# A change to a kernel

A Trainium2 kernel in Tile for eight cores. Each change is traced through the code before it is run; then its result is given, and at the end why.

## The inputs

From the reference program:

~~~python
D_MODEL = 1024
BATCH = 1
SEQ = 512
DEPTH = 1
D_CONV = 512
CONV_GROUPS = 8
CONV_WIDTH = 3
HG_HEADS = 4
HG_KD = 128
HG_VD = 128
D_HG = HG_HEADS * HG_KD
D_MIX = D_CONV + D_HG
D_IN = 3 * D_CONV + 4 * D_HG
CHUNK = 32
PEER_HEADS = 8
N_KEYS = 128
N_EXPERTS = N_KEYS * N_KEYS
D_QUERY = 256
HALF_Q = D_QUERY // 2
PEER_TOPK = 16
TOKEN_BLOCK = 128
EPS = 1e-6
kernel_name = "hymba_conv_hgrn2_peer_block"
_drawn_inputs = setup_float32
def setup_float32(seed: int = 0) -> dict:
    key = jax.random.key(0)
    ks = jax.random.split(key, 16)
    f32 = jnp.float32
    nrm = lambda k, shp: jax.random.normal(k, shp, f32)
    return {
        "x": nrm(ks[0], (BATCH, SEQ, D_MODEL)),
        "norm_mix": 1.0 + 0.02 * nrm(ks[1], (DEPTH, D_MODEL)),
        "w_in": nrm(ks[2], (DEPTH, D_MODEL, D_IN)) * D_MODEL ** -0.5,
        "conv_w": nrm(ks[3], (DEPTH, CONV_WIDTH, D_CONV)) * CONV_WIDTH ** -0.5,
        "conv_gain": 1.0 + 0.02 * nrm(ks[4], (DEPTH, D_CONV)),
        "hg_lb_logits": 0.1 * nrm(ks[5], (DEPTH + 1, D_HG)),
        "hg_gain": 1.0 + 0.02 * nrm(ks[6], (DEPTH, HG_VD)),
        "w_out": nrm(ks[7], (DEPTH, D_MIX, D_MODEL)) * D_MIX ** -0.5,
        "norm_ffn": 1.0 + 0.02 * nrm(ks[8], (DEPTH, D_MODEL)),
        "peer_wq": nrm(ks[9], (DEPTH, D_MODEL, PEER_HEADS * D_QUERY)) * D_MODEL ** -0.5,
        "peer_keys": nrm(ks[10], (DEPTH, PEER_HEADS, 2, N_KEYS, HALF_Q)) * HALF_Q ** -0.5,
        "peer_u": nrm(ks[11], (DEPTH, N_EXPERTS, D_MODEL)) * D_MODEL ** -0.5,
        "peer_v": nrm(ks[12], (DEPTH, N_EXPERTS, D_MODEL)) * PEER_HEADS ** -0.5,
        "norm_f": 1.0 + 0.02 * nrm(ks[13], (D_MODEL,)),
    }
def setup_float32(seed=0):
    import zlib
    import numpy as np
    out = dict(_drawn_inputs(seed))
    spreads = {}
    factors = {'conv_gain': 8.456,
     'hg_lb_logits': 5.408,
     'hg_gain': 12.493,
     'norm_ffn': 8.644,
     'norm_f': 7.547}
    for name, (base, spread) in spreads.items():
        noise = np.random.default_rng([zlib.crc32(name.encode()), seed]).standard_normal(out[name].shape)
        drawn = base * np.exp(spread * noise) if base else spread * noise
        out[name] = __import__('jax').numpy.asarray(drawn.astype(out[name].dtype))
    for name, factor in factors.items():
        out[name] = (out[name] * factor).astype(out[name].dtype)
    return out
def setup_inputs():
    return {k: jnp.asarray(v).astype(jnp.bfloat16) for k, v in setup_float32(0).items()}
~~~

## The kernel

This version passes the check below.

~~~python
from contextlib import ExitStack
from concourse import mybir
import concourse.bass as bass
BF = mybir.dt.bfloat16
F32 = mybir.dt.float32
U32 = mybir.dt.uint32
U16 = mybir.dt.uint16
U8 = mybir.dt.uint8
AF = mybir.ActivationFunctionType
OP = mybir.AluOpType
EPS = 1e-6
G8 = [list(range(8))]
ALL = ("core_a", "core_b", "hbm")
def input_shard_spec():
    return {
        "conv_w": (None, None, ALL),
        "conv_gain": (None, ALL),
        "hg_lb_logits": (None, ("core_a", "core_b")),
        "hg_gain": (None, "hbm"),
        "peer_wq": (None, None, ALL),
        "peer_keys": (None, ALL, None, None, None),
        "peer_u": (None, ALL, None),
        "peer_v": (None, ALL, None),
    }
NB = 1
QS = 128.0 ** -0.5
TB = 512 // NB
TO = 64 // NB
ND = 128 // TO
DW = 1024 // ND
NJ = DW // 128
NT = TB // 128
NC = TB // 32
GB = 4 // NB
CB = [(0, 1, 16), (1, 1, 8), (2, 2, 5), (4, 4, 3), (8, 8, 1)]
NCAND = sum(na * nb for _, na, nb in CB)
def kernel(tc, ins, outs):
    nc = tc.nc
    with ExitStack() as st:
        body(st, tc, nc, ins, outs)
def body(st, tc, nc, ins, outs):
    cst = st.enter_context(tc.sbuf_pool(name="cst", bufs=1))
    wk = st.enter_context(tc.sbuf_pool(name="wk", bufs=1))
    mstack = ExitStack()
    mp = mstack.enter_context(tc.sbuf_pool(name="mp", bufs=1))
    ps = st.enter_context(tc.psum_pool(name="ps", bufs=1))
    dr = st.enter_context(tc.tile_pool(name="dr", bufs=1, space=bass.MemoryType.DRAM))
    def bank(name, k, dt=F32):
        return ps.tile([128, 512 if dt == F32 else 1024], dt, name=name, tag=f"k{k}", bufs=1)
    def after(later, *earlier):
        for e in earlier:
            tc.add_manual_dep(later.ins, e.ins.name, mybir.DependencyInfo(mybir.DependencyClass.NoSync, mybir.DependencyReason.DATA), reason="order")
        return later
    class InOrder:
        def __init__(self, eng):
            self.eng, self.last = eng, None
        def __getattr__(self, name):
            fn = getattr(self.eng, name)
            def call(*a, **k):
                got = fn(*a, **k)
                if self.last is not None:
                    after(got, self.last)
                self.last = got
                return got
            return call
    ve, ac, pe = InOrder(nc.vector), InOrder(nc.scalar), InOrder(nc.tensor)
    prm = cst.tile([24, 128], BF, name="prm")
    ve.memset(prm[:], 0.0)
    ac.preload_act_table_set("sigmoid_and_others")
    wz = cst.tile([128, 512], BF, name="wz")
    ve.memset(wz[:], 0.0)
    pz = bank("pz", 4)
    for _ in range(5):
        pe.matmul(pz[:], lhsT=wz[:, 0:128], rhs=wz[:], start=True, stop=True)
    def coll(o, i, op=None, stream=None, **kw):
        red = "reduce" in kw
        with tc.collective(replica_groups=G8, shared_outs=[o], shared_ins=[i] if red else [], sems=1, stream=stream) as cc:
            if red:
                kw["op"] = op
            inc = cc.remote_dma_broadcast_einops(o, i, remote_sem=cc.sems[0], **kw)
            cc.wait_inc(cc.sems[0], inc, acquire=[o], acquire_for_writing=[i] if red else [])
    gp = InOrder(nc.gpsimd)
    idn = cst.tile([128, 128], BF, name="idn")
    gp.memset(idn[:], 0.0)
    gp.affine_select(idn[:], idn[:], pattern=[[-1, 128]], compare_op=OP.not_equal, fill=1.0, base=0, channel_multiplier=1)
    x_in = ins["x"][0]
    xt = mp.tile([128, 4, 1024], BF, name="xt")
    for t in range(4):
        nc.sync.dma_start(out=xt[:, t], in_=x_in[t * 128:(t + 1) * 128, :])
    nc.scalar.dma_start(out=prm[0:8, :], in_=ins["norm_mix"][0].rearrange("(a b) -> a b", b=128))
    nc.scalar.dma_start(out=prm[8:16, :], in_=ins["norm_ffn"][0].rearrange("(a b) -> a b", b=128))
    nc.scalar.dma_start(out=prm[16:19, 0:64], in_=ins["conv_w"][0])
    gp.dma_start(out=prm[20:22, :], in_=ins["hg_lb_logits"][:, :])
    gp.dma_start(out=prm[19:20, 0:64], in_=ins["conv_gain"][:, :])
    gp.dma_start(out=prm[22:23, 64:128], in_=ins["hg_gain"][:, :])
    pid = nc.sync.partition_id()
    hid = pid // 2
    wt = mp.tile([128, 8, 576], BF, name="wt")
    wr = ins["w_in"][0].rearrange("(k p) c -> p k c", p=128)
    for dst, off, n, idx in ((0, 2048, 128, hid), (256, 512, 64, pid), (320, 2560, 64, pid), (128, 1536, 128, hid),
                             (384, 0, 64, pid), (448, 3072, 64, pid), (512, 1024, 64, pid)):
        nc.sync.dma_start(out=wt[:, :, dst:dst + n], in_=wr[:, :, bass.ds(idx * n + off, n)])
    wq = mp.tile([128, 8, 256], BF, name="wq")
    nc.sync.dma_start(out=wq[:], in_=ins["peer_wq"][0].rearrange("(k p) c -> p k c", p=128))
    kys = mp.tile([128, 2, 128], BF, name="kys")
    nc.sync.dma_start(out=kys[:], in_=ins["peer_keys"][0, 0].rearrange("t n d -> n t d"))
    vs = wk.tile([128, 16, 1024], BF, name="vs")
    u_src = ins["peer_u"][0].rearrange("(i e) d -> e i d", e=128)
    v_src = ins["peer_v"][0].rearrange("(i e) d -> e i d", e=128)
    nc.sync.dma_start(out=vs[:, 0:4], in_=u_src[:, 0:4])
    xown = mp.tile([128, DW], BF, name="xown")
    for d in range(ND):
        nc.sync.dma_start(out=xown[d * TO:(d + 1) * TO, :], in_=x_in[bass.ds(pid * TO, TO), d * DW:(d + 1) * DW])
    wo = mp.tile([128, 8, 1024], BF, name="wo")
    for hf in range(2):
        nc.sync.dma_start(out=wo[hf * 64:(hf + 1) * 64],
                          in_=ins["w_out"][0, hf * 512:(hf + 1) * 512].rearrange("(r p) d -> p r d", p=64))
    gf = cst.tile([64, 256], BF, name="gf")
    nc.sync.dma_start(out=vs[:, 4:6], in_=u_src[:, 4:6])
    for h in range(2):
        nc.sync.dma_start(out=gf[h * 32:(h + 1) * 32], in_=ins["norm_f"].rearrange("(f h c) -> h f c", f=2, h=2)[h]
                          .unsqueeze(0).to_broadcast([16, 2, 256]))
    mhalf = cst.tile([128, 4], F32, name="mhalf")
    gp.memset(mhalf[:], -0.5)
    epst = cst.tile([128, 1], F32, name="epst")
    gp.memset(epst[:], EPS)
    def early_constants():
        rmask = cst.tile([128, 16, 32], F32, name="rmask")
        gp.memset(rmask[:], 1.0)
        gp.memset(rmask[:, :, 0:1], 0.0)
        mask4 = cst.tile([128, 4], BF, name="mask4")
        gp.memset(mask4[:], 1.0)
        gp.affine_select(mask4[:], mask4[:], pattern=[[-32, 4]], compare_op=OP.is_ge, fill=0.0, base=0, channel_multiplier=1)
        gp.affine_select(mask4[:], mask4[:], pattern=[[32, 4]], compare_op=OP.is_ge, fill=0.0, base=31, channel_multiplier=-1)
        return rmask, mask4
    def late_constants():
        ones = cst.tile([128, 64], BF, name="ones")
        gp.memset(ones[:], 1.0)
        cmask = cst.tile([128, 128], BF, name="cmask")
        gp.memset(cmask[:], 1.0)
        gp.affine_select(cmask[:], cmask[:], pattern=[[1, 128]], compare_op=OP.is_ge, fill=0.0, base=0, channel_multiplier=-1)
        for j in range(1, 4):
            gp.affine_select(cmask[:, j * 32:(j + 1) * 32], cmask[:, j * 32:(j + 1) * 32], pattern=[[0, 32]],
                             compare_op=OP.is_ge, fill=0.0, base=-32 * j, channel_multiplier=1)
        return ones, cmask
    def last_constants():
        pairm = cst.tile([128, ND, TO], F32, name="pairm")
        gp.memset(pairm[:], 0.0)
        for k in range(ND):
            gp.affine_select(pairm[:], pairm[:], pattern=[[0, ND], [-1, TO]], compare_op=OP.not_equal, fill=1.0,
                             base=-TO * k, channel_multiplier=1)
        pair8 = cst.tile([64, 2, 16, 2], F32, name="pair8")
        gp.memset(pair8[:], 0.0)
        for h in range(2):
            for f in range(2):
                gp.affine_select(pair8[:], pair8[:], pattern=[[0, 2], [-2, 16], [0, 2]], compare_op=OP.not_equal, fill=1.0,
                                 base=-32 * h - f, channel_multiplier=1)
        return pairm, pair8
    ht = mp.tile([128, 8, TB], BF, name="ht")
    ss = mp.tile([128, NT + 1], F32, name="ss")
    ms = mp.tile([128, NT], F32, name="ms")
    rs = mp.tile([128, NT], F32, name="rs")
    rsp = mp.tile([128, 2, NT], BF, name="rsp")
    msp = mp.tile([128, 2, NT], BF, name="msp")
    def sumsq(t, lo, hi, eng, acc):
        junk = mp.tile([128, 1024], BF, name="junk", bufs=2)
        if eng is ac:
            ac.activation(junk[:, lo:hi], xt[:, t, lo:hi], AF.Square, accum_out=acc)
        else:
            ve.scalar_tensor_tensor(junk[:, lo:hi], xt[:, t, lo:hi], 1.0, xt[:, t, lo:hi], op0=OP.mult, op1=OP.mult, accum_out=acc)
    tps = [bank("tp", k2, BF) for k2 in range(4)]
    pp = bank("pp", 7, BF)
    for t in range(NT):
        for k in range(8):
            o0 = k % 2 * 512 + t * 128
            pe.transpose(tps[k // 2][:, o0:o0 + 128], xt[:, t, k * 128:(k + 1) * 128], idn[:])
        if t == 2:
            pe.transpose(pp[:, 0:24], prm[:], idn[0:24, 0:24])
    sumsq(0, 0, 1024, ac, ss[:, 0:1])
    sumsq(1, 0, 1024, ve, ss[:, 1:2])
    sumsq(2, 0, 1024, ac, ss[:, 2:3])
    sumsq(3, 0, 512, ve, ss[:, 3:4])
    prc = cst.tile([128, 24], F32, name="prc")
    ve.tensor_copy(prc[:], pp[:, 0:24])
    sumsq(3, 512, 1024, ac, ss[:, 4:5])
    gp.tensor_scalar(ms[:, 0:3], ss[:, 0:3], 1.0 / 1024, EPS, op0=OP.mult, op1=OP.add)
    gp.tensor_tensor(rs[:, 0:3], ms[:, 0:3], mhalf[:, 0:3], op=OP.pow)
    gp.tensor_tensor(ss[:, 3:4], ss[:, 3:4], ss[:, 4:5], op=OP.add)
    gp.tensor_scalar(ms[:, 3:4], ss[:, 3:4], 1.0 / 1024, EPS, op0=OP.mult, op1=OP.add)
    gp.tensor_tensor(rs[:, 3:4], ms[:, 3:4], mhalf[:, 3:4], op=OP.pow)
    for k in (0, 2, 1, 3, 4, 6, 5, 7):
        src = tps[k // 2][:, k % 2 * 512:(k % 2 + 1) * 512]
        if k in (2, 3, 6):
            ac.activation(ht[:, k], src, AF.Copy, scale=prc[:, k:k + 1])
        else:
            ve.tensor_scalar(ht[:, k], src, prc[:, k:k + 1], None, op0=OP.mult)
    ve.tensor_copy(rsp[:, 0], rs[:])
    ve.tensor_sub(rsp[:, 1], rs[:], rsp[:, 0])
    lbd = cst.tile([128, 3], F32, name="lbd")
    ve.tensor_sub(lbd[:, 1:2], prc[:, 20:21], prc[:, 21:22])
    ac.activation(lbd[:, 0:1], lbd[:, 1:2], AF.Sigmoid)
    ve.tensor_scalar(lbd[:, 1:2], lbd[:, 0:1], -1.0, 1.0, op0=OP.mult, op1=OP.add)
    ve.tensor_scalar(lbd[:, 2:3], lbd[:, 0:1], -1.0, None, op0=OP.add)
    rmask, mask4 = early_constants()
    dg = cst.tile([128, 3, 64], BF, name="dg")
    gp.memset(dg[64:128], 0.0)
    uu = mp.tile([128, TB + 2], BF, name="uu")
    gp.memset(uu[64:128], 0.0)
    gp.memset(uu[0:64, 0:2], 0.0)
    for j in range(3):
        gp.tensor_scalar(dg[0:64, j], idn[0:64, 0:64], prc[0:64, 16 + j:17 + j], None, op0=OP.mult)
    gp.tensor_scalar(ms[:], ms[:], 64 * EPS, None, op0=OP.mult)
    gp.tensor_copy(msp[:, 0], ms[:])
    gp.tensor_sub(msp[:, 1], ms[:], msp[:, 0])
    hgs = cst.tile([128, 1], F32, name="hgs")
    gp.tensor_scalar(hgs[:], prc[:, 22:23], QS, None, op0=OP.mult)
    mh = wk.tile([128, 8, 256], BF, name="mh")
    wqT = mp.tile([128, 2, 8, 128], BF, name="wqT")
    kyT = mp.tile([128, 2, 128], BF, name="kyT")
    def evac(eng, out, in_):
        if eng is ac:
            ac.activation(out, in_, AF.Copy)
        else:
            ve.tensor_copy(out, in_)
    tqs = {}
    def wq_turn(p, k_, k0=0, k1=8):
        if k0 == 0:
            tqs[p] = bank("tq", k_, BF)
        for k in range(k0, k1):
            pe.transpose(tqs[p][:, k * 128:(k + 1) * 128], wq[:, k, p * 128:(p + 1) * 128], idn[:])
    def wq_keep(p, eng):
        evac(eng, wqT[:, p].rearrange("p a b -> p (a b)"), tqs[p][:])
    tks = []
    def prep_ky(k_):
        tp = bank("tky", k_, BF)
        tks.append(tp)
        for p in range(2):
            pe.transpose(tp[:, p * 128:(p + 1) * 128], kys[:, p], idn[:])
    def keep_ky(eng):
        evac(eng, kyT[:].rearrange("p a b -> p (a b)"), tks[0][:, 0:256])
    pms = {}
    def mh_mul(k, k_):
        pm = pms[k] = bank("pm", k_)
        for kk in range(2):
            for p in range(2):
                o0 = kk * 256 + p * 128
                pe.matmul(pm[:, o0:o0 + 128], lhsT=wqT[:, p, k + kk], rhs=kyT[:, p], start=True, stop=True)
    def mh_keep(k, eng):
        evac(eng, mh[:, k:k + 2].rearrange("p a b -> p (a b)"), pms[k][:])
    ut = wk.tile([128, 16, 8, 128], BF, name="ut")
    hold = []
    tus = {}
    def u_turn(i, k_, k0=0, k1=8):
        if k0 == 0:
            tus[i] = bank("tu", k_, BF)
        for k in range(k0, k1):
            pe.transpose(tus[i][:, k * 128:(k + 1) * 128], vs[:, i, k * 128:(k + 1) * 128], idn[:])
    def u_keep(i, eng):
        evac(eng, ut[:, i].rearrange("p a b -> p (a b)"), tus[i][:])
    def proj_part(p, c0, m, k0, k1):
        for k in range(k0, k1):
            pe.matmul(p[0:m, 0:TB], lhsT=wt[:, k, c0:c0 + m], rhs=ht[:, k], start=(k == 0), stop=(k == 7))
    def proj(c0, m, name, tag):
        p = bank(name, tag)
        for k in range(8):
            pe.matmul(p[0:m, 0:TB], lhsT=wt[:, k, c0:c0 + m], rhs=ht[:, k], start=(k == 0), stop=(k == 7))
        return p
    def spread(p, m, terms):
        for t in range(NT):
            for c in range(2):
                pe.matmul(p[0:m, t * 128:(t + 1) * 128], lhsT=terms[:, c, t:t + 1].to_broadcast([128, m]), rhs=idn[:],
                          start=(c == 0), stop=(c == 1))
    pf = bank("pf", 4)
    proj_part(pf, 0, 128, 0, 7)
    prs = bank("prs", 6)
    spread(prs, 128, rsp)
    proj_part(pf, 0, 128, 7, 8)
    rsb = mp.tile([128, TB], F32, name="rsb")
    ac.activation(rsb[:], prs[:, 0:TB], AF.Copy)
    sf = mp.tile([128, TB], F32, name="sf")
    H2 = [slice(0, 256), slice(256, 512)]
    for z in H2:
        ve.tensor_mul(sf[:, z], pf[:, z], rsb[:, z])
    rq = mp.tile([128, TB], F32, name="rq")
    ac.activation(rq[0:64], prs[0:64, 0:TB], AF.Square)
    ac.activation(rq[64:128], prs[64:128, 0:TB], AF.Copy)
    for z in H2:
        ac.activation(sf[:, z], sf[:, z], AF.Sigmoid)
    ac.preload_act_table_set("natural_log_exp_and_others")
    kh = mp.tile([128, TB], F32, name="kh")
    ve.tensor_scalar(kh[:], sf[:], lbd[:, 2:3], lbd[:, 1:2], op0=OP.mult, op1=OP.add)
    lf = mp.tile([128, TB], F32, name="lf")
    for z in H2:
        ac.activation(lf[:, z], sf[:, z], AF.Ln, bias=lbd[:, 0:1], scale=lbd[:, 1:2])
    phv = proj(256, 128, "phv", 7)
    vT = mp.tile([128, TB], BF, name="vT")
    ve.tensor_mul(vT[:], phv[:, 0:TB], rq[:])
    gc = mp.tile([128, TB], F32, name="gc")
    for z in H2:
        ve.tensor_tensor_scan(gc[:, z], rmask[:].rearrange("p a b -> p (a b)")[:, z], lf[:, z], 0.0, op0=OP.mult, op1=OP.add)
    pcc, pg = bank("pcc", 6), bank("pg", 4)
    def proj_cg(k0, k1):
        for k in range(k0, k1):
            for p, z in ((pcc, 0), (pg, 64)):
                pe.matmul(p[z:z + 64, 0:TB], lhsT=wt[:, k, 384 + z:448 + z], rhs=ht[:, k], start=(k == 0), stop=(k == 7))
    proj_cg(0, 4)
    tv = bank("tv", 0, BF)
    for t in range(NT):
        pe.transpose(tv[:, t * 64:(t + 1) * 64], vT[64:128, t * 128:(t + 1) * 128], idn[64:128, 64:128])
    proj_cg(4, 8)
    vn = mp.tile([128, NT, 64], BF, name="vn")
    ac.activation(vn[:].rearrange("p a b -> p (a b)"), tv[:, 0:NT * 64], AF.Copy)
    em = mp.tile([128, TB], F32, name="em")
    for z in H2:
        ac.activation(em[:, z], gc[:, z], AF.Exp, scale=-1.0)
    eg = mp.tile([128, TB], F32, name="eg")
    ac.activation(eg[:], gc[:], AF.Exp)
    ac.preload_act_table_set("silu_and_others")
    vb = mp.tile([128, NT, 4, 64], BF, name="vb")
    dec = mp.tile([128, 32, NC], F32, name="dec")
    gp.memset(dec[:, :, 0:1], 0.0)
    pay = mp.tile([128, 8, 2, TO], BF, name="pay")
    gp.memset(pay[0:64, :, 1], 0.0)
    for t in range(NT):
        gp.tensor_tensor(vb[:, t], vn[:, t].unsqueeze(1).to_broadcast([128, 4, 64]),
                         mask4[:].unsqueeze(2).to_broadcast([128, 4, 64]), op=OP.mult)
    gp.tensor_copy(dec[:, :, 1:NC], eg[:].rearrange("p (n c) -> p n c", c=32)[:, 0:NC - 1, 31:32]
                   .rearrange("p n o -> p o n").to_broadcast([128, 32, NC - 1]))
    kd = mp.tile([128, TB], BF, name="kd")
    for z in H2:
        ve.tensor_mul(kd[:, z], kh[:, z], em[:, z])
    ve.tensor_mul(uu[0:64, 2:], vT[0:64], pcc[0:64, 0:TB])
    pq = bank("pq", 5)
    proj_part(pq, 128, 128, 0, 7)
    tk = bank("tk", 1, BF)
    for t in range(NT):
        pe.transpose(tk[:, t * 128:(t + 1) * 128], kd[:, t * 128:(t + 1) * 128], idn[:])
    proj_part(pq, 128, 128, 7, 8)
    pb, pc = bank("pb", 0), bank("pc", 7)
    def proj_b(k0, k1):
        for k in range(k0, k1):
            pe.matmul(pb[64:128, 0:TB], lhsT=wt[:, k, 512:576], rhs=ht[:, k], start=(k == 0), stop=(k == 7))
            if k >= 5:
                j = k - 5
                pe.matmul(pc[0:64, 0:TB], lhsT=dg[:, j], rhs=uu[:, j:j + TB], start=(j == 0), stop=(j == 2))
    proj_b(0, 2)
    sg = mp.tile([128, TB], F32, name="sg")
    ve.tensor_mul(sg[64:128], pg[64:128, 0:TB], rsb[64:128])
    ac.activation(sg[64:128], sg[64:128], AF.Silu)
    kn = mp.tile([128, NT, 128], BF, name="kn")
    for z in range(2):
        ve.tensor_copy(kn[:, 2 * z:2 * z + 2].rearrange("p a b -> p (a b)"), tk[:, H2[z]])
    sst = mp.tile([128, 64, NC], BF, name="sst")
    ssc = mp.tile([128, NC, 64], BF, name="ssc")
    kvp, kvs = [], []
    for v2 in range(2):
        kv = bank("kv", 2 + v2)
        kvs.append(kv[:, 0:32 * NC].rearrange("p (v n) -> p n v", n=NC))
        ve.memset(kvs[v2][:, 0], 0.0)
        kvp.append(kv)
    for v2 in range(2):
        for t in range(NT):
            n = 4 if t < NT - 1 else 3
            pe.matmul(kvs[v2][:, 1 + 4 * t:1 + 4 * t + n], lhsT=kn[:, t], rhs=vb[:, t, 0:n, v2 * 32:(v2 + 1) * 32],
                      start=True, stop=True, skip_group_check=True)
    sq = mp.tile([128, TB], F32, name="sq")
    ve.tensor_mul(sq[:], pq[:, 0:TB], rsb[:])
    ac.activation(sq[:], sq[:], AF.Silu)
    ac.preload_act_table_set("natural_log_exp_and_others")
    proj_b(2, 8)
    qd = mp.tile([128, TB], BF, name="qd")
    ones, cmask = late_constants()
    gp.tensor_mul(qd[:], sq[:], eg[:])
    def state_scan(v2):
        ve.tensor_tensor_scan(sst[:, v2 * 32:(v2 + 1) * 32].rearrange("p v n -> p (v n)"), kvp[v2][:, 0:32 * NC],
                              dec[:].rearrange("p v n -> p (v n)"), 0.0, op0=OP.add, op1=OP.mult)
    def state_turn(eng, lo, hi):
        o, i = ssc[:, :, lo:hi].rearrange("p n v -> p v n"), sst[:, lo:hi]
        if eng is ac:
            ac.activation(o, i, AF.Copy)
        else:
            eng.tensor_copy(o, i)
    state_scan(0)
    state_turn(gp, 0, 16)
    pairm, pair8 = last_constants()
    pa = bank("pa", 4)
    for t in range(NT):
        pe.matmul(pa[:, t * 128:(t + 1) * 128], lhsT=kd[:, t * 128:(t + 1) * 128],
                  rhs=qd[:, t * 128:(t + 1) * 128], start=True, stop=True)
    wq_turn(0, 1)
    state_scan(1)
    cs = mp.tile([128, TB], F32, name="cs")
    ac.activation(cs[64:128], pc[0:64, 0:TB], AF.Copy)
    state_turn(ac, 16, 64)
    yy = mp.tile([64, TB], F32, name="yy")
    ve.tensor_mul(yy[:], pb[64:128, 0:TB], cs[64:128])
    y2 = mp.tile([64, TB], BF, name="y2")
    ac.activation(y2[:], yy[:], AF.Square)
    at = mp.tile([128, NT, 128], BF, name="at")
    ve.tensor_tensor(at[:], pa[:, 0:TB].rearrange("p (a b) -> p a b", b=128),
                     cmask[:].unsqueeze(1).to_broadcast([128, NT, 128]), op=OP.mult)
    wq_keep(0, ve)
    po = bank("po", 5)
    psy = bank("psy", 6)
    for t in range(NT):
        for c in range(2):
            pe.matmul(psy[0:64, t * 128:(t + 1) * 128], lhsT=msp[:, c, t:t + 1].to_broadcast([128, 64]), rhs=idn[:],
                      start=(t == 0 and c == 0), stop=False, skip_group_check=True)
    for n in range(NC):
        pe.matmul(po[64:128, n * 32:(n + 1) * 32], lhsT=ssc[:, n], rhs=qd[:, n * 32:(n + 1) * 32],
                  start=(n == 0), stop=False, skip_group_check=True)
    pe.matmul(psy[0:64, 0:TB], lhsT=ones[0:64], rhs=y2[:], start=False, stop=True, skip_group_check=True)
    for t in range(NT):
        pe.matmul(po[64:128, t * 128:(t + 1) * 128], lhsT=vn[:, t], rhs=at[:, t], start=False, stop=(t == NT - 1),
                  skip_group_check=True)
    ry = mp.tile([64, TB], F32, name="ry")
    ac.activation(ry[:], psy[0:64, 0:TB], AF.Ln, scale=1.0 / 64)
    o2 = mp.tile([128, TB], BF, name="o2")
    def head_out(z):
        ve.scalar_tensor_tensor(pay[64:128, z * 4:z * 4 + 4, 0], po[64:128, z * 256:z * 256 + 256].rearrange("p (s t) -> p s t", s=4),
                                hgs[64:128], sg[64:128, z * 256:z * 256 + 256].rearrange("p (s t) -> p s t", s=4),
                                op0=OP.mult, op1=OP.mult)
    def head_sq(z):
        ac.activation(o2[64:128, z * 256:z * 256 + 256], po[64:128, z * 256:z * 256 + 256], AF.Square, scale=QS)
    head_out(1)
    head_sq(0)
    head_sq(1)
    u_turn(0, 3)
    wq_turn(1, 2, 0, 4)
    head_out(0)
    ac.activation(ry[:], ry[:], AF.Exp, scale=-0.5)
    pss = bank("pss", 0)
    pe.matmul(pss[64:128, 0:TB], lhsT=ones[64:128], rhs=o2[64:128], start=True, stop=True)
    ve.scalar_tensor_tensor(pay[0:64, :, 0], yy[:].rearrange("p (s t) -> p s t", s=8), prc[0:64, 19:20],
                            ry[:].rearrange("p (s t) -> p s t", s=8), op0=OP.mult, op1=OP.mult)
    ac.activation(pay[64:128, :, 1], pss[64:128, 0:TB].rearrange("p (s t) -> p s t", s=8), AF.Copy)
    ve.tensor_copy(vs[:, 6:16:2, 0:1], pay[:, 0:5, 0, 0:1])
    for lo in range(6, 16, 2):
        nc.sync.dma_start(out=vs[:, lo:lo + 2], in_=u_src[:, lo:lo + 2])
    mr = mp.tile([128, 8, 2, TO], BF, name="mr")
    coll(mr[:].rearrange("p r c t -> p r (c t)"), pay[:].rearrange("p s c t -> p s (c t)"), stream="a", rearrange="R p S f -> S p R f")
    wq_turn(1, 2, 4, 8)
    prep_ky(1)
    u_turn(1, 7)
    u_turn(2, 6)
    u_turn(3, 4)
    u_keep(0, ac)
    wq_keep(1, ve)
    keep_ky(ve)
    u_keep(1, ac)
    mh_mul(0, 0)
    mh_mul(2, 2)
    u_turn(4, 1)
    u_turn(5, 3)
    s2 = mp.tile([128, 4, TO], F32, name="s2")
    mv = mr[64:128].rearrange("p (h e) c t -> p h e c t", e=2)
    ve.tensor_add(s2[64:128], mv[:, :, 0, 1], mv[:, :, 1, 1])
    ac.activation(s2[64:128], s2[64:128], AF.Ln, bias=epst[64:128], scale=1.0 / 128)
    ac.activation(s2[64:128], s2[64:128], AF.Exp, scale=-0.5)
    u_keep(2, ve)
    mx = mp.tile([128, 8, TO], BF, name="mx")
    gp.tensor_copy(mx[0:64], mr[0:64, :, 0])
    for e in range(2):
        ve.tensor_mul(mx[64:128].rearrange("p (h e) t -> p h e t", e=2)[:, :, e], mv[:, :, e, 0], s2[64:128])
    u_keep(3, ac)
    px = bank("px", 5)
    for r in (0, 2, 4, 6, 1, 3, 5, 7):
        for d in range(ND):
            pe.matmul(px[d * TO:(d + 1) * TO, 0:DW], lhsT=mx[:, r], rhs=wo[:, r, d * DW:(d + 1) * DW],
                      start=(r == 0), stop=(r == 7))
    mh_keep(0, ve)
    mh_keep(2, ve)
    u_keep(4, ve)
    u_keep(5, ac)
    u_turn(6, 7)
    u_turn(7, 6)
    x1 = mp.tile([128, DW], F32, name="x1")
    s1 = mp.tile([128, 2], F32, name="s1")
    junk = mp.tile([128, 1024], BF, name="junk", bufs=2)
    hv2 = [slice(z * (DW // 2), (z + 1) * (DW // 2)) for z in range(2)]
    for z in range(2):
        ve.tensor_add(x1[:, hv2[z]], xown[:, hv2[z]], px[:, hv2[z]])
        if z == 0:
            ac.activation(junk[:, hv2[z]], x1[:, hv2[z]], AF.Square, accum_out=s1[:, z:z + 1])
        else:
            ve.scalar_tensor_tensor(junk[:, hv2[z]], x1[:, hv2[z]], 1.0, x1[:, hv2[z]], op0=OP.mult, op1=OP.mult,
                                    accum_out=s1[:, z:z + 1])
    pr = bank("pr", 5)
    for z in range(2):
        pe.matmul(pr[:, 0:1], lhsT=pairm[:].rearrange("p a b -> p (a b)"), rhs=s1[:, z:z + 1], start=(z == 0), stop=(z == 1))
    u_turn(8, 1)
    mh_mul(4, 2)
    u_keep(6, ve)
    u_keep(7, ve)
    r1 = mp.tile([128, 1], F32, name="r1")
    ac.activation(r1[:], pr[:, 0:1], AF.Ln, bias=epst[:], scale=1.0 / 1024)
    ac.activation(r1[:], r1[:], AF.Exp, scale=-0.5)
    u_keep(8, ac)
    h2 = mp.tile([128, DW], BF, name="h2")
    ZJ = [(0, 1), (1, 1), (2, 2)]
    KS = [[d * NJ + j0 + j for d in range(ND) for j in range(nj)] for j0, nj in ZJ]
    hx = []
    for z, (j0, nj) in enumerate(ZJ):
        zc = slice(j0 * 128, (j0 + nj) * 128)
        ve.tensor_scalar(h2[:, zc], x1[:, zc], r1[:], None, op0=OP.mult)
        if z < 2:
            pt = bank("pt", (4, 0)[z], BF)
        o0 = 256 if z == 2 else 0
        for j in range(nj):
            pe.transpose(pt[:, o0 + j * 128:o0 + (j + 1) * 128], h2[:, (j0 + j) * 128:(j0 + j + 1) * 128], idn[:])
        hx.append(pt[:, o0:o0 + nj * 128])
    hap = []
    for z, (j0, nj) in enumerate(ZJ):
        hs = mp.tile([128, 2 * nj, TO], BF, name=f"hs{z}")
        ve.tensor_tensor(hs[:].rearrange("p (d j) t -> p j d t", j=nj),
                         hx[z].rearrange("p (j d t) -> p j d t", d=ND, j=nj),
                         prc[:, 8:16].rearrange("p (d j) -> p j d", j=NJ)[:, j0:j0 + nj].unsqueeze(3)
                         .to_broadcast([128, nj, ND, TO]), op=OP.mult)
        hz = wk.tile([128, 8, 2 * nj, TO], BF, name=f"ha{z}")
        coll(hz[:].rearrange("p r k t -> p r (k t)"), hs[:].rearrange("p k t -> p (k t)"), stream=f"b{z}", repeat="R p f -> S p R f")
        hap.append(hz)
    pus = {}
    def upart(i, z):
        if z == 0:
            pus[i] = bank("pu", 7 if i == 2 else (5, 4)[i % 2])
        nz = len(KS[z])
        for n in range(nz):
            pe.matmul(pus[i][:, 0:TB].rearrange("p (g r t) -> p g r t", g=GB, r=8), lhsT=ut[:, i, KS[z][n]],
                      rhs=hap[z][:, :, n].rearrange("p r (g t) -> p g r t", g=GB), start=(z == 0 and n == 0),
                      stop=(z == 2 and n == nz - 1))
        if z == 2:
            ac.activation(ag[:, i], pus[i][:, 0:TB], AF.Gelu)
    xd = dr.tile([TO, 1024], F32, name="xd")
    for d in range(ND):
        nc.sync.dma_start(out=xd[:, d * DW:(d + 1) * DW], in_=x1[d * TO:(d + 1) * TO, :])
    xf = wk.tile([64, GB, 256], F32, name="xf")
    for h in range(2):
        nc.sync.dma_start(out=xf[h * 32:(h + 1) * 32, 0:GB - 1],
                          in_=xd[:].rearrange("(g t) (f h c) -> h (t f) g c", g=GB, f=2, h=2)[h, :, 0:GB - 1])
    nc.sync.dma_start(out=xf[:, GB - 1], in_=xd[:].rearrange("(g t) (q c) -> g (t q) c", g=GB, q=4)[GB - 1])
    gq = wk.tile([64, 256], BF, name="gq")
    nc.sync.dma_start(out=gq[:], in_=ins["norm_f"].rearrange("(q c) -> q c", q=4).unsqueeze(0).to_broadcast([16, 4, 256]))
    mh_mul(6, 3)
    u_turn(9, 7)
    u_turn(10, 6)
    u_turn(11, 1)
    u_keep(9, ac)
    u_keep(10, ac)
    ac.preload_act_table_set("gelu_and_others")
    mh_keep(4, ve)
    mh_keep(6, ve)
    u_keep(11, ve)
    upart(0, 0)
    upart(1, 0)
    upart(2, 0)
    mstack.close()
    w2 = st.enter_context(tc.sbuf_pool(name="w2", bufs=2, reuse_waits="tile"))
    pair4 = w2.tile([64, 16, 4], F32, name="pair4", bufs=1)
    pick = w2.tile([128, 4, 16, 4], BF, name="pick", bufs=1)
    iox = w2.tile([128, 128, 16], BF, name="iox", bufs=1)
    gp.iota(iox[:], [[1, 128], [0, 16]], base=0, channel_multiplier=0, allow_small_or_imprecise_dtypes=True)
    def tail_constants():
        gp.memset(pair4[:], 0.0)
        for q in range(4):
            gp.affine_select(pair4[:], pair4[:], pattern=[[-4, 16], [0, 4]], compare_op=OP.not_equal, fill=1.0,
                             base=-q, channel_multiplier=1)
        gp.memset(pick[:], 0.0)
        for q in range(4):
            for r in range(8):
                gp.affine_select(pick[:, q, :, q], pick[:, q, :, q], pattern=[[-1, 16]], compare_op=OP.not_equal, fill=1.0,
                                 base=-16 * r, channel_multiplier=1)
    R = [dict() for _ in range(GB)]
    def score(g):
        sc = bank("sc", (0, 3, 6, 2)[g])
        hg = w2.tile([128, 8, 8, 16], BF, name="hg", bufs=4)
        ks = [k for z in range(3) for k in KS[z]]
        for z, (j0, nj) in enumerate(ZJ):
            (ve if g < 2 else gp).tensor_copy(hg[:, 2 * j0:2 * (j0 + nj)], hap[z][:, :, :, g * 16:(g + 1) * 16]
                                              .rearrange("p r k t -> p k r t"))
        for n in range(8):
            pe.matmul(sc[:, 0:256], lhsT=hg[:, n].rearrange("p r t -> p (r t)"), rhs=mh[:, ks[n]],
                      start=(n == 0), stop=(n == 7))
        R[g]["sc"] = sc
    def route1(g):
        sc = R[g]["sc"]
        tv = w2.tile([128, 2, 16], F32, name="tv")
        ti = w2.tile([128, 2, 16], U32, name="ti")
        sc2 = w2.tile([128, 2, 128], F32, name="sc2")
        tf = w2.tile([128, 2, 16], F32, name="tf")
        cd = w2.tile([128, NCAND], F32, name="cd")
        code = w2.tile([128, NCAND, 2], U16, name="code")
        m16 = w2.tile([128, 16], F32, name="m16")
        cd2 = w2.tile([128, NCAND], F32, name="cd2")
        nm = w2.tile([128, 1], F32, name="nm")
        th = w2.tile([128, NCAND], F32, name="th")
        R[g].update(cd=cd, code=code, m16=m16, th=th, nm=nm)
        s = [sc[:, p * 128:(p + 1) * 128] for p in range(2)]
        for p in range(2):
            yield ve.max(tv[:, p, 0:8], s[p])
        for p in range(2):
            yield ve.match_replace(sc2[:, p], tv[:, p, 0:8], s[p], -3e38)
            yield ve.max_index(ti[:, p, 0:8], tv[:, p, 0:8], s[p])
        for p in range(2):
            yield ve.max(tv[:, p, 8:16], sc2[:, p])
        o0 = 0
        for a0, na, nb in CB:
            n = na * nb
            shp = [128, na, nb]
            ca = tv[:, 0, a0:a0 + na].unsqueeze(2).to_broadcast(shp)
            cb_ = tv[:, 1, 0:nb].unsqueeze(1).to_broadcast(shp)
            yield ve.tensor_tensor(cd[:, o0:o0 + n].rearrange("p (a b) -> p a b", b=nb), ca, cb_, op=OP.add)
            o0 += n
        yield ve.max_index(ti[:, 0, 8:16], tv[:, 0, 8:16], sc2[:, 0])
        yield ve.max(m16[:, 0:8], cd[:])
        yield ve.max_index(ti[:, 1, 8:16], tv[:, 1, 8:16], sc2[:, 1])
        yield ve.tensor_scalar(nm[:], m16[:, 0:1], -0.5, None, op0=OP.mult)
        yield ve.match_replace(cd2[:], m16[:, 0:8], cd[:], -3e38)
        yield ve.tensor_scalar(tf[:, 0], ti[:, 0], 256.0, None, op0=OP.mult)
        yield ve.tensor_copy(tf[:, 1], ti[:, 1])
        yield ve.max(m16[:, 8:16], cd2[:])
        o0 = 0
        for a0, na, nb in CB:
            n = na * nb
            shp = [128, na, nb]
            ia = tf[:, 0, a0:a0 + na].unsqueeze(2).to_broadcast(shp)
            ib = tf[:, 1, 0:nb].unsqueeze(1).to_broadcast(shp)
            yield ve.tensor_tensor(code[:, o0:o0 + n, 0].rearrange("p (a b) -> p a b", b=nb), ia, ib, op=OP.add)
            o0 += n
    def route_tanh(g):
        ac.activation(R[g]["th"][:], R[g]["cd"][:], AF.Tanh, bias=R[g]["nm"][:], scale=0.5)
    def route2(g):
        cd, code, m16, th = (R[g][n] for n in ("cd", "code", "m16", "th"))
        dn = w2.tile([128, NCAND], F32, name="dn")
        zz = w2.tile([128, 1], F32, name="zz")
        sel = w2.tile([128, 16], F32, name="sel")
        cf2 = w2.tile([128, NCAND], F32, name="cf2")
        lst = w2.tile([128, 3, 16], BF, name="lst")
        R[g]["lst"] = lst
        yield ve.tensor_scalar(dn[:], th[:], -1.0, 1.0, op0=OP.mult, op1=OP.add)
        yield ve.reciprocal(dn[:], dn[:])
        yield ve.scalar_tensor_tensor(th[:], th[:], 1.0, dn[:], op0=OP.add, op1=OP.mult)
        yield ve.scalar_tensor_tensor(code[:, :, 1].bitcast(BF), cd[:], m16[:, 15:16], th[:], op0=OP.is_ge, op1=OP.mult, accum_out=zz[:])
        cf = code[:].rearrange("p a b -> p (a b)").bitcast(F32)
        yield ve.max(sel[:, 0:8], cf)
        yield ve.reciprocal(zz[:], zz[:])
        yield ve.match_replace(cf2[:], sel[:, 0:8], cf, 0.0)
        yield ve.max(sel[:, 8:16], cf2[:])
        sb8 = sel[:].bitcast(U8).rearrange("p (k c) -> p k c", c=4)
        yield ve.tensor_copy(lst[:, 0], sb8[:, :, 1])
        yield ve.tensor_copy(lst[:, 1], sb8[:, :, 0])
        yield ve.tensor_scalar(lst[:, 2], sel[:].bitcast(BF).rearrange("p (k c) -> p k c", c=2)[:, :, 1], zz[:], None, op0=OP.mult)
    def weave(*gens):
        gens = list(gens)
        while gens:
            gens = [x for x in gens if next(x, None) is not None]
    def send_list(g):
        lst = R[g]["lst"]
        tp = bank("tl", 7 if g % 2 else 1, BF)
        for c in range(3):
            pe.transpose(tp[0:16, c * 128:(c + 1) * 128], lst[:, c], idn[:])
        ls = w2.tile([16, 8, 3, 16], BF, name="ls")
        ac.activation(ls[:].rearrange("k s c t -> k c s t"), tp[0:16, 0:384].rearrange("k (c s t) -> k c s t", c=3, s=8), AF.Copy)
        lr = w2.tile([128, 3, 16], BF, name="lr")
        coll(lr[:].rearrange("p c t -> p (c t)"), ls[:].rearrange("k s c t -> k s (c t)"), stream="l", rearrange="R k S f -> S (R k) f")
        R[g]["lr"] = lr
    def route3(g):
        lr = R[g]["lr"]
        e1 = w2.tile([128, 128, 16], BF, name="e1")
        e2 = w2.tile([128, 128, 16], BF, name="e2")
        shp = [128, 128, 16]
        ve.tensor_tensor(e2[:], iox[:], lr[:, 1].unsqueeze(1).to_broadcast(shp), op=OP.is_equal)
        ve.tensor_tensor(e1[:], iox[:], lr[:, 0].unsqueeze(1).to_broadcast(shp), op=OP.is_equal)
        (nc.gpsimd if g < 2 else ve).tensor_tensor(e1[:], e1[:], lr[:, 2].unsqueeze(1).to_broadcast(shp), op=OP.mult)
        R[g]["e"] = (e1, e2)
    def weights(g, t4):
        e1, e2 = R[g]["e"]
        if t4 == 0:
            R[g]["wtl"] = w2.tile([128, 8, 16, 16], BF, name="wtl")
        wtl = R[g]["wtl"]
        pw = bank("pw", 3 if t4 % 2 else 0)
        for tt in range(4):
            t = t4 * 4 + tt
            pe.matmul(pw[:, tt * 128:(tt + 1) * 128], lhsT=e2[:, :, t], rhs=e1[:, :, t], start=True, stop=True)
        ac.activation(wtl[:].rearrange("p s i t -> p (s i) t")[:, :, t4 * 4:(t4 + 1) * 4].rearrange("p i t -> p t i"),
                      pw[:].rearrange("p (t i) -> p t i", t=4), AF.Copy)
        if t4 < 3:
            return
        wr_ = w2.tile([128, 8, 16, 16], BF, name="wr_", bufs=4)
        coll(wr_[:].rearrange("p r i t -> p r (i t)"), wtl[:].rearrange("p s i t -> p s (i t)"), stream="w", rearrange="R p S f -> S p R f")
        R[g]["w"] = wr_
    ag = w2.tile([128, 16, TB], BF, name="ag", bufs=1)
    def upass(i):
        for z in range(3):
            upart(i, z)
    def weigh(g, lo, hi):
        if lo == 0:
            R[g]["wv"] = w2.tile([128, 16, 8, 16], BF, name="wv")
        ve.tensor_tensor(R[g]["wv"][:, lo:hi], ag[:, lo:hi, g * 128:(g + 1) * 128].rearrange("p i (r t) -> p i r t", r=8),
                         R[g]["w"][:, :, lo:hi].rearrange("p r i t -> p i r t"), op=OP.mult)
    def vpass(g, h, middle=None):
        wv = R[g]["wv"]
        if h == 0:
            R[g]["yb"] = w2.tile([128, 1024], BF, name="yb")
            R[g]["yr"] = w2.tile([64, 256], BF, name="yr")
        yb, yr = R[g]["yb"], R[g]["yr"]
        def product(py, cols, n):
            for i in range(16):
                pe.matmul(py, lhsT=wv[:, i].rearrange("p r t -> p (r t)"),
                          rhs=vs[:, i].rearrange("p (f h c) -> p h f c", f=2, h=2)[:, h, cols], start=(i == 0), stop=(i == 15))
                if i == n and middle:
                    middle()
        if g == GB - 1 and h == 1:
            for f in range(2):
                py = bank("py", (7, 3)[f])
                product(py[:, 0:256], f, 99)
                evac(ac if f == 0 else ve, yb[:, 512 + f * 256:768 + f * 256], py[:, 0:256])
                hand_over(yb[:, 512 + f * 256:768 + f * 256], f"b{f}")
                if f == 0 and middle:
                    middle()
            return
        py = bank("py", 6 + h)
        product(py[:].rearrange("p (f c) -> p f c", f=2), slice(0, 2), 5)
        evac(ac if h == 0 else ve, yb[:, h * 512:(h + 1) * 512], py[:])
        if g == GB - 1:
            hand_over(yb[:, 0:512], "a")
        else:
            coll(yr[h * 32:(h + 1) * 32], yb[:, h * 512:(h + 1) * 512], op=OP.add, stream=f"r{h}",
                 reduce="R (S p) (f c) -> S (p f) c", sizes={"S": 8, "f": 2})
    parts = []
    def hand_over(src, stream):
        z = w2.tile([128, src.shape[1]], BF, name=f"z{len(parts)}", bufs=1)
        coll(z[:], src, stream=stream, rearrange="R (S p) c -> S (R p) c", sizes={"S": 8})
        parts.append(z)
    def last_final():
        g = GB - 1
        terms = [(idn[0:64, 0:64], xs[:, c]) for c in range(2)]
        cols = [(0, 0), (0, 256), (1, 0), (2, 0)]
        for q, (n, c0) in zip((0, 2, 1, 3), cols):
            terms.append((pick[:, q].rearrange("p a b -> p (a b)"), parts[n][:, c0:c0 + 256]))
        px = bank("px", 1)
        for n, (w, r) in enumerate(terms):
            pe.matmul(px[0:64, 0:256], lhsT=w, rhs=r, start=(n == 0), stop=(n == len(terms) - 1))
        jk = w2.tile([64, 256], F32, name="jk")
        sx = w2.tile([64, 1], F32, name="sx")
        ac.activation(jk[:], px[0:64, 0:256], AF.Square, accum_out=sx[:])
        pr = bank("pr", 4)
        pe.matmul(pr[0:64, 0:1], lhsT=pair4[:].rearrange("p a b -> p (a b)"), rhs=sx[:], start=True, stop=True)
        rx = w2.tile([64, 1], F32, name="rx")
        ac.activation(rx[:], pr[0:64, 0:1], AF.Ln, bias=epst[0:64], scale=1.0 / 1024)
        ac.activation(rx[:], rx[:], AF.Exp, scale=-0.5)
        of = w2.tile([64, 256], BF, name="of")
        ve.scalar_tensor_tensor(of[:], px[0:64, 0:256], rx[:], gq[:], op0=OP.mult, op1=OP.mult)
        oa = w2.tile([64, 8, 256], BF, name="oa")
        dst = outs[0][0].rearrange("(r j t) (q c) -> j (t q) r c", r=8, j=GB, q=4)[g]
        for z in range(2):
            zp = slice(z * 32, (z + 1) * 32)
            coll(oa[zp], of[zp], stream=("g1", "a")[z], repeat="R p f -> S p R f")
            (nc.sync if z == 0 else nc.scalar).dma_start(out=dst[zp], in_=oa[zp])
    def final(g):
        xo = w2.tile([64, 256], F32, name="xo")
        jk = w2.tile([64, 256], F32, name="jk")
        sx = w2.tile([64, 1], F32, name="sx")
        for h in range(2):
            z = slice(h * 32, (h + 1) * 32)
            ve.tensor_add(xo[z], xf[z, g], R[g]["yr"][z])
            ve.scalar_tensor_tensor(jk[z], xo[z], 1.0, xo[z], op0=OP.mult, op1=OP.mult, accum_out=sx[z])
        pr = bank("pr", 1)
        pe.matmul(pr[0:64, 0:1], lhsT=pair8[:].rearrange("p a b c -> p (a b c)"), rhs=sx[:], start=True, stop=True)
        rx = w2.tile([64, 1], F32, name="rx")
        ac.activation(rx[:], pr[0:64, 0:1], AF.Ln, bias=epst[0:64], scale=1.0 / 1024)
        ac.activation(rx[:], rx[:], AF.Exp, scale=-0.5)
        of = w2.tile([64, 256], BF, name="of")
        ve.scalar_tensor_tensor(of[:], xo[:], rx[:], gf[:], op0=OP.mult, op1=OP.mult)
        oa = w2.tile([64, 8, 256], BF, name="oa")
        coll(oa[:], of[:], stream=f"g{g % 2}", repeat="R p f -> S p R f")
        for h in range(2):
            dst = outs[0][0].rearrange("(r j t) (f h c) -> j h (t f) r c", r=8, j=GB, f=2, h=2)[g, h]
            nc.sync.dma_start(out=dst, in_=oa[h * 32:(h + 1) * 32])
    u = iter(range(16))
    def us(n):
        for _ in range(n):
            upass(next(u))
    first = [next(u) for _ in range(3)]
    for i in first:
        upart(i, 1)
    ve.tensor_copy(vs[:].rearrange("p (c i) d -> p c i d", i=4)[:, 0:3, 0, 0:1], hap[2][:, 0, 0:3, 0:1])
    score(0)
    score(1)
    for i in first:
        upart(i, 2)
    for c4 in range(3):
        nc.sync.dma_start(out=vs[:, c4 * 4:(c4 + 1) * 4], in_=v_src[:, c4 * 4:(c4 + 1) * 4])
    weave(route1(0), route1(1))
    score(2)
    score(3)
    u_turn(12, 1)
    u_keep(12, ac)
    u_turn(13, 7)
    u_keep(13, ac)
    us(1)
    route_tanh(0)
    route_tanh(1)
    weave(route2(0), route2(1))
    us(1)
    u_turn(14, 1)
    u_keep(14, ac)
    us(1)
    u_turn(15, 7)
    u_keep(15, ac)
    nc.sync.dma_start(out=vs[:, 12:16], in_=v_src[:, 12:16])
    weave(route1(2), route1(3))
    us(1)
    send_list(0)
    send_list(1)
    us(1)
    route_tanh(2)
    route_tanh(3)
    route3(0)
    us(2)
    weave(route2(2), route2(3))
    us(1)
    send_list(2)
    send_list(3)
    route3(1)
    us(1)
    route3(2)
    weights(0, 0); weights(0, 1); us(1); weights(0, 2); weights(0, 3); us(1)
    weights(1, 0); weights(1, 1); us(1); weights(1, 2); weights(1, 3)
    weigh(0, 0, 8)
    us(1)
    weights(2, 0); weights(2, 1)
    weigh(0, 8, 13)
    weigh(0, 13, 16)
    route3(3)
    ac.preload_act_table_set("natural_log_exp_and_others")
    vpass(0, 0, lambda: (weights(2, 2), weights(2, 3)))
    weigh(1, 0, 16)
    vpass(0, 1, lambda: (weights(3, 0), weights(3, 1)))
    weights(3, 2)
    weights(3, 3)
    weigh(2, 0, 16)
    xs = w2.tile([64, 2, 256], BF, name="xs", bufs=1)
    ve.tensor_copy(xs[:, 0], xf[:, GB - 1])
    ve.tensor_sub(xs[:, 1], xf[:, GB - 1], xs[:, 0])
    tail_constants()
    for g in range(1, GB):
        vpass(g, 0)
        vpass(g, 1, lambda: final(g - 1))
        if g == 1:
            weigh(3, 0, 16)
    last_final()
~~~

## The check

Each version is built for the chip and then run in the instruction-level simulator with its race detector on. The run must end, and the outputs must be finite and agree with the reference within bounds. A version can fail by a data race, a semaphore race, a deadlock, NaN or inf, wrong values, a read of memory that it has not written, or a refusal by the build. The simulator fills memory that was never written with NaN and refuses most reads of bytes that still belong to an earlier tile. Tile gives a tile its slot at its first write; tiles of one tag take their slots in the order in which the code first writes them, while other ready work may be reordered; a deadlock over slots is found when the kernel is built.

## Change 1, to the kernel above

~~~diff
--- before.py
+++ after.py
@@ -107,7 +107,9 @@
     vs = wk.tile([128, 16, 1024], BF, name="vs")
     u_src = ins["peer_u"][0].rearrange("(i e) d -> e i d", e=128)
     v_src = ins["peer_v"][0].rearrange("(i e) d -> e i d", e=128)
-    nc.sync.dma_start(out=vs[:, 0:4], in_=u_src[:, 0:4])
+    ut = wk.tile([128, 16, 8, 128], BF, name="ut")
+    for k in range(8):
+        nc.sync.dma_start_transpose(out=ut[:, 0:4, k], in_=ins["peer_u"][0, 0:512, k * 128:(k + 1) * 128])
     xown = mp.tile([128, DW], BF, name="xown")
     for d in range(ND):
         nc.sync.dma_start(out=xown[d * TO:(d + 1) * TO, :], in_=x_in[bass.ds(pid * TO, TO), d * DW:(d + 1) * DW])
@@ -190,12 +192,13 @@
     gp.tensor_tensor(rs[:, 3:4], ms[:, 3:4], mhalf[:, 3:4], op=OP.pow)
     for k in (0, 2, 1, 3, 4, 6, 5, 7):
         src = tps[k // 2][:, k % 2 * 512:(k % 2 + 1) * 512]
+        if k == 7:
+            ve.tensor_copy(rsp[:, 0], rs[:])
+            ve.tensor_sub(rsp[:, 1], rs[:], rsp[:, 0])
         if k in (2, 3, 6):
             ac.activation(ht[:, k], src, AF.Copy, scale=prc[:, k:k + 1])
         else:
             ve.tensor_scalar(ht[:, k], src, prc[:, k:k + 1], None, op0=OP.mult)
-    ve.tensor_copy(rsp[:, 0], rs[:])
-    ve.tensor_sub(rsp[:, 1], rs[:], rsp[:, 0])
     lbd = cst.tile([128, 3], F32, name="lbd")
     ve.tensor_sub(lbd[:, 1:2], prc[:, 20:21], prc[:, 21:22])
     ac.activation(lbd[:, 0:1], lbd[:, 1:2], AF.Sigmoid)
@@ -247,8 +250,6 @@
                 pe.matmul(pm[:, o0:o0 + 128], lhsT=wqT[:, p, k + kk], rhs=kyT[:, p], start=True, stop=True)
     def mh_keep(k, eng):
         evac(eng, mh[:, k:k + 2].rearrange("p a b -> p (a b)"), pms[k][:])
-    ut = wk.tile([128, 16, 8, 128], BF, name="ut")
-    hold = []
     tus = {}
     def u_turn(i, k_, k0=0, k1=8):
         if k0 == 0:
@@ -425,7 +426,6 @@
     head_out(1)
     head_sq(0)
     head_sq(1)
-    u_turn(0, 3)
     wq_turn(1, 2, 0, 4)
     head_out(0)
     ac.activation(ry[:], ry[:], AF.Exp, scale=-0.5)
@@ -441,13 +441,8 @@
     coll(mr[:].rearrange("p r c t -> p r (c t)"), pay[:].rearrange("p s c t -> p s (c t)"), stream="a", rearrange="R p S f -> S p R f")
     wq_turn(1, 2, 4, 8)
     prep_ky(1)
-    u_turn(1, 7)
-    u_turn(2, 6)
-    u_turn(3, 4)
-    u_keep(0, ac)
     wq_keep(1, ve)
     keep_ky(ve)
-    u_keep(1, ac)
     mh_mul(0, 0)
     mh_mul(2, 2)
     u_turn(4, 1)
@@ -457,12 +452,10 @@
     ve.tensor_add(s2[64:128], mv[:, :, 0, 1], mv[:, :, 1, 1])
     ac.activation(s2[64:128], s2[64:128], AF.Ln, bias=epst[64:128], scale=1.0 / 128)
     ac.activation(s2[64:128], s2[64:128], AF.Exp, scale=-0.5)
-    u_keep(2, ve)
     mx = mp.tile([128, 8, TO], BF, name="mx")
     gp.tensor_copy(mx[0:64], mr[0:64, :, 0])
     for e in range(2):
         ve.tensor_mul(mx[64:128].rearrange("p (h e) t -> p h e t", e=2)[:, :, e], mv[:, :, e, 0], s2[64:128])
-    u_keep(3, ac)
     px = bank("px", 5)
     for r in (0, 2, 4, 6, 1, 3, 5, 7):
         for d in range(ND):
~~~

### Trace

1. The diff, in order.
 - Hunk 1: the load of `vs[:, 0:4]` goes. `ut` (wk, 16·8·128 bf16, 32 KiB per partition) is declared earlier. Eight transposing DMAs on the SP queue write `ut[:, 0:4, k]` from `peer_u` rows 0:512, columns k·128 to k·128+128.
 - Hunk 2: the two `rsp` instructions move in front of the k == 7 evacuation on `ve`.
 - Hunk 3: the old `ut` declaration and `hold` go.
 - Hunk 4: `u_turn(0, 3)` goes, a user of tag k3.
 - Hunk 5: `u_turn(1, 7)`, `u_turn(2, 6)`, `u_turn(3, 4)`, `u_keep(0, ac)` and `u_keep(1, ac)` go (tags k7, k6, k4).
 - Hunk 6: `u_keep(2, ve)` and `u_keep(3, ac)` go.

2. Does the transposing DMA put the same numbers where `u_turn` did? The old route had `vs[e, i, d] = u[i*128+e, d]`. Block k was transposed to `[d, e]`, then copied by `u_keep` to `ut[:, i]` flattened as (k, e). So `ut[d, i, k, e] = u[i*128+e, k*128+d]`. In the new route, trip k = 0 reads rows 0:512 and columns 0:128. The transpose is [128, 512], with column r = i·128+e. The destination `ut[:, 0:4, 0]` is [128, 4, 128], which in (i, e) order is r = 0..511. Trip k = 3 takes columns 384:512, and trip k = 7 takes 896:1024 into `ut[:, 0:4, 7]`. Read row-major, the layout agrees at first, middle and last trip.

3. Is the operand legal? The Trainium skill's DMA page asks for an HWDGE issuer, an SBUF destination, a 2-byte dtype, a partition dimension that is a multiple of 16, and 32-byte alignment. The issuer is `nc.sync`, `ut` is SBUF and bf16, and `peer_u` arrives as bfloat16. Sizes are 512 rows, 128 columns and 128 destination partitions. Each run is 256 bytes and starts at i·2048 + k·256 bytes past the tile start, a multiple of 32 within the tile. The destination steps partitions in dim 0 only. One question stays open on the page: the output has three dims against a two-dim input, and (i, e) cannot merge because i steps 1024 elements. The builder's reading of that form is not among the printed lines, so no refusal can be derived from it; it remains a risk.

4. Could transposes corrupt one another? All eight are issued from SP, and no other line transposes by DMA, so there is one descriptor stream. The silent-corruption case needs two.

5. Transposes beside remote writes: the first collective's data is `pay`, in stream "a". The skill's hang page needs writes and transposes in flight together that close a cycle of cores or SEngines. Tile serializes transposes against remote-DMA sends, and all eight transposes precede the first `coll` in program order. A core's data send therefore follows its own transposes, which breaks a cycle made of data sends. Remote ready signals might go out earlier, since `mr` is free from the start; how the collective issues them is not printed. The `pay` data itself depends on `x`, `w_in`, the projections and the scans, so the data send comes long after the start.

6. Are the bytes of `vs[:, 0:4]` read before anything writes them? Readers of `vs` as u are the `u_turn` calls. The survivors are 4 and 5 (loaded by `vs[:, 4:6]`), 6 to 11, and 12 to 15 (loaded in pairs by `for lo in range(6, 16, 2)`). Calls 0 to 3 are all gone. The next touch of slots 0:4 is the one-element write `vs[:].rearrange(...)[:, 0:3, 0, 0:1]` on `ve`, covering i = 0, 4, 8. Then `vs[:, 0:4]` is loaded whole from `v_src`. Reads in `product` follow those loads, so no NaN arises.

7. Does any reader of `ut[:, 0..3]` lose its writer? `upart(0, 0)`, `upart(1, 0)` and `upart(2, 0)` read `ut[:, i, KS[z][n]]`, and `us` takes i = 3 first. All eight k of i = 0..3 are written by the eight trips. Tile tracks the DMA write and matmul read of one tile, and supplies the wait on the DMA's full completion. The evacuations `u_keep(4, ve)` and later write `ut[:, 4]` upward, disjoint bytes.

8. Leftover names: `u_keep(i)` for i < 4 would raise a KeyError on `tus`; none remains. `hold` is used nowhere else. `ut` is defined before the loop and before `u_keep`. It is the same 32 KiB in the same wk pool, so the space is unchanged.

9. PSUM tags after the removals.
 - k3 now runs `kv` (v2 = 1), then `tu` for 5. Its release needs `state_scan(1)`, earlier on `ve`.
 - k7 runs `pc`, then `tu` for 6. `pc` is read by the `cs` copy, earlier on `ac`.
 - k6 runs `psy`, then `tu` for 7. `psy` is read by the `ry` Ln.
 - k4 runs `pa`, then `pt` for z = 0. `pa` is read by the `at` product.
 - k1 runs `tky`, then `tu` for 4; `keep_ky(ve)` releases it. It sits after `wq_keep(1, ve)`, whose transposes `wq_turn(1, 2, 4, 8)` precede `prep_ky` on PE.
 Each release lies in an instruction that does not depend on the newcomer, so no cycle forms among the in-order chains.

10. Waits that left with the removed blocks: `u_keep(0)` to `u_keep(3)` held only their own `tu` banks and `ut` parts. On `ac`, `s2`'s Ln now follows earlier activations directly; its input comes from `ve`, a tracked edge. On `ve`, `mh_keep(0)` still waits for `mh_mul(0, 0)`. That one needs `wqT` and `kyT`, written by `wq_keep` and `keep_ky` before it.

11. The `rsp` move: `rs` is written by `gp` in two pieces, `rs[:, 0:3]` and `rs[:, 3:4]`, both traced before the loop. Those need `ss` from `ac` and `ve` instructions earlier in their chains, and `mhalf`. None needs `ht`, so `ve` waiting before k = 7 cannot close a cycle. `spread(prs, 128, rsp)` still comes after. `ht[:, 7]` is merely later.

12. Weighing: no printed line gives a race, an unwritten read or a slot cycle. The riskiest new access is `out=ut[:, 0:4, k]`, three-dimensional against `[512, 128]`. Its element order closes through `evac(eng, ut[:, i].rearrange("p a b -> p (a b)"), tus[i][:])`, which fixes the same (i, k, e) layout. A refusal of that shape, or trouble with early ready signals, remains possible but rests on unseen behaviour. The forecast is that the version passes.

Verdict before the run: it passes the check (chance of passing: 62 in 100).

### Result

The version was refused by the build.

~~~text
AssertionError: DMA transpose output [[16384, 128], [1024, 4], [1, 128]] ([step, size] per dimension) must address, in order, exactly what the instruction writes: on each of 128 partitions, 1 run(s) of 512 consecutive elements, one per 128 source columns. Each run starts 1024 elements after the one before: the output's middle step rounded toward 0 to a multiple of 16, or 0 with no middle dimension or one of size 1. A contiguous [128, 1, 512] output always matches.
~~~

## Trying a fix

The build refuses the output `ut[:, 0:4, k]`. Its steps are the message's own: 16384 between partitions, 1024 between the four i (8·128 elements), 1 along e. The source `peer_u[0, 0:512, k * 128:(k + 1) * 128]` has 512 rows and 128 columns, so the instruction writes one run of 512 consecutive elements per partition. Four runs of 128, 1024 apart, are not that. The new loop over k set this off; steps 3 and 12 left the shape only as an open risk. A repair must keep the layout `u_keep` gave, so `ut` cannot be reordered. Splitting the 512 rows by i leaves 128 rows and 128 columns per transfer, hence one run of 128, which is exactly `ut[:, i, k]`. No other line transposes by DMA.

~~~diff
--- before.py
+++ after.py
@@ -109,6 +109,7 @@
     v_src = ins["peer_v"][0].rearrange("(i e) d -> e i d", e=128)
     ut = wk.tile([128, 16, 8, 128], BF, name="ut")
-    for k in range(8):
-        nc.sync.dma_start_transpose(out=ut[:, 0:4, k], in_=ins["peer_u"][0, 0:512, k * 128:(k + 1) * 128])
+    for i in range(4):
+        for k in range(8):
+            nc.sync.dma_start_transpose(out=ut[:, i, k], in_=ins["peer_u"][0, i * 128:(i + 1) * 128, k * 128:(k + 1) * 128])
     xown = mp.tile([128, DW], BF, name="xown")
     for d in range(ND):
~~~

Each output is now [[16384, 128], [1, 128]]: one contiguous run per partition for 128 source columns, with no middle dimension, and element e comes from row i·128+e. The count rises from 8 to 32 transposes, all on SP, in one stream; space is unchanged. What remains is a fault behind the refusal, such as a conflict between transposes and early remote signals, or wrong values in the simulator's transpose. Neither is indicated by a printed line. Chance of passing: 77 in 100.

The patched version passed the check.

The pass confirms that one contiguous run per partition is accepted and the values in `ut` are right for the check; the patched version was not run on a chip. It cures the fault and keeps the change, giving up only the count: 32 transposes instead of 8. "`ut` cannot be reordered" is too strong: with k outside i, `u_keep` and `upart` rewritten to match, each 512-element run would be contiguous, though no run tested that.

## Why change 1 failed

The rule, from the message, is that the output's middle step only spaces successive runs, one per 128 source columns; it cannot cut the source rows of one run. Before the change, `u_turn` and `u_keep` handled one i at a time, and the 1024-element step between blocks of `ut` never stood inside one operand.

On a chip. The build refuses this version, so no program exists and nothing reaches a chip.

The trace in hindsight. Step 3 went wrong at "Each run is 256 bytes": that is the run in the access pattern, while the instruction writes 1024 bytes in one run on each partition. It rightly saw that "(i, e) cannot merge because i steps 1024 elements", and rightly left the form open.

Step 2 had assumed without checking that the instruction walks the output access pattern row-major, as an ordinary copy would; its agreement "at first, middle and last trip" rests on that reading. The printed shapes gave the warning: the source rows of one trip become elements along a partition, and `ut` holds only 128 contiguous elements per (i, k). Step 12 named this operand as the riskiest, yet took its element order to be closed by the old `evac` line, which shows where the values must land and not what the transpose writes, and still forecast a pass.

The `ut` layout of step 2, the PSUM orders of step 9 and the `rsp` order of step 11 match the code, and the patched version shows no second fault in the check.

To carry over. When a DMA transpose replaces on-chip transposes, check that each partition of the output takes the source rows as one contiguous run per 128 source columns; a destination that splits the rows over a stride needs a separate transpose for each block of rows, or a layout in which the rows of one transpose are contiguous.
